# A change to a kernel

A Trainium2 kernel in raw Bass. Each change is traced through the code before it is run; then its result is given, and at the end why.

## The inputs

From the reference program:

~~~python
D_MODEL = 1024
BATCH = 1
SEQ = 1024
DEPTH = 1
CHUNK = 64
S5_WIDTH = 512
S5_GROUP = 16
S5_GROUPS = S5_WIDTH // S5_GROUP
S5_STATE = 64
CONV_WIDTH = 512
CONV_K = 3
ATTN_HEADS = 8
HEAD_DIM = 64
ATTN_WIDTH = ATTN_HEADS * HEAD_DIM
Q_BLOCK = 128
N_BRANCH = 3
MIX_WIDTH = S5_WIDTH + CONV_WIDTH + ATTN_WIDTH
D_FF = 4 * D_MODEL
IN_WIDTH = S5_WIDTH + 3 * CONV_WIDTH + 3 * ATTN_WIDTH + ATTN_HEADS + N_BRANCH * D_MODEL
EPS = 1e-6
NEG_INF = -1e30
N_HEADS = 4
MIX_W = N_HEADS * HEAD_DIM
N_BRANCH_2 = 4
ATT_LEFT_CHUNKS = 8
ATT_BAND = (ATT_LEFT_CHUNKS + 1) * CHUNK
REL_MAX = 256
REL_SIZE = REL_MAX + CHUNK
NEG_BIG = -1e30
HG_BLOCK = 16
LOG_FLOOR = 1e-30
GM_BLOCK = 128
GM_GROUPS = N_HEADS
GM_GROUP_W = MIX_W // GM_GROUPS
CONV_W = 4
LRU_C = 8.0
FFN_HIDDEN = ((8 * D_MODEL // 3 + 255) // 256) * 256
IN_SIZES = [MIX_W] * 11 + [N_BRANCH_2 * D_MODEL]
IN_COLS = sum(IN_SIZES)
_first_inputs = second_inputs
_narrow_inputs = second_inputs
def setup_inputs(seed=0):
    out = dict(first_inputs(seed))
    for name, value in second_inputs(seed + 1).items():
        if name != "x":
            out[name + "_2"] = value
    return out
def setup_inputs(seed=0):
    import zlib
    import numpy as np
    out = dict(_drawn_inputs(seed))
    spreads = {}
    factors = {'b_gate': 8.0,
     's5_a_re': 8.0,
     's5_b_re': 3.307,
     's5_b_im': 3.329,
     's5_c_re': 3.293,
     's5_c_im': 3.295}
    for name, (base, spread) in spreads.items():
        noise = np.random.default_rng([zlib.crc32(name.encode()), seed]).standard_normal(out[name].shape)
        drawn = base * np.exp(spread * noise) if base else spread * noise
        out[name] = __import__('jax').numpy.asarray(drawn.astype(out[name].dtype))
    for name, factor in factors.items():
        out[name] = (out[name] * factor).astype(out[name].dtype)
    return out
~~~

## The kernel

This version passes the check below. Parts that the changes do not touch are left out, as marked.

~~~python
# ... lines 1 to 3 stand in the diff
import concourse.bass as bass
from concourse import mybir
from concourse.alu_op_type import AluOpType as ALU
P = 128
L = 1024
D = 1024
KT = D // P
HALF = 512
HD = 64
EPS = 1e-6
S5_G, S5_P, S5_H = 32, 64, 16
PAIRS = S5_G // 2
T = 8
CH = L // T
FOX_HEADS = 8
FF1 = 4096
BAND_HEADS = 4
LEFT = 512
BAND = LEFT + P
# ... lines 23 to 30 left out
AX = mybir.AxisListType
U_, X_, B_, C_, Q_, K_, V_, F_, GATE1 = 0, 4, 8, 12, 16, 20, 24, 28, 29
N1 = 53
AQ, AK, AV, BQ, BF, BI, BG, CU, CV, DX, DG, GATE2 = 0, 2, 4, 6, 8, 10, 12, 14, 16, 18, 20, 22
# ... lines 35 to 45 left out
COUNTERS = []
class Lane:
    def __init__(self, engine, sem, start):
        self.engine, self.sem = engine, sem
        self.n = start
        self.here = self.per = 0
# ... lines 52 to 54 left out
    def after(self, *marks):
        for m in marks:
            if m is not None:
                self.engine.wait_ge(m[0], m[1])
        return self.engine
    def then(self, *marks):
        return self.after((self.sem, self.n), *marks)
    def mark(self, instruction):
        instruction.then_inc(self.sem, self.unit)
        self.n = self.n + self.unit
        self.here += self.unit
        return (self.sem, self.n)
    def last(self):
        return (self.sem, self.n)
    def turn_ago(self, mark):
        return (self.sem, mark[1] - self.per)
class Count(Lane):
    def __init__(self, sem, unit=16):
        self.sem, self.unit = sem, unit
        COUNTERS.append(self)
        self.n = self.here = self.per = 0
@contextmanager
def loop(nc, turns, per):
    start = {c: c.n for c in per}
    fixed = {c: c.n for c in COUNTERS if c not in per}
    with nc.Fori(0, turns) as i:
# ... lines 81 to 83 left out
        assert all(c.here == per[c] for c in per), [(c.sem.name, c.here) for c in per]
        assert all(c.n is fixed[c] for c in fixed), [c.sem.name for c in fixed if c.n is not fixed[c]]
# ... lines 86 to 91 left out
def _build(nc, ctx, t, out):
    def sb(at, name, shape, dt=F32, line=LINE):
        fill = -(-(-nc.sbuf_base // 32) * 32) % line // 4
        if 4 * math.prod(shape[1:]) >= line and fill:
            at.enter_context(nc.sbuf_tensor(name + "_fill", [P, fill], F32))
        return at.enter_context(nc.sbuf_tensor(name, shape, dt))
    def sem(name):
        return ctx.enter_context(nc.semaphore(name))
    def scratch(name, shape):
        return nc.dram_tensor(name, shape, F32, kind="Internal").ap()
    proj1, proj2 = scratch("proj1", (N1, P, L)), scratch("proj2", (N2, P, L))
    mixed1 = scratch("mixed1", (12, P, L))
    mixed2 = scratch("mixed2", (8, P, L))
    x0, x1, x2, x3 = (scratch(n, (KT, P, L)) for n in ("x0", "x1", "x2", "x3"))
    fox_cum = scratch("fox_cum", (FOX_HEADS, L))
    fox_log = scratch("fox_log", (P, L * FOX_HEADS // P))
    s5_u = scratch("s5_u", (4 * P, T, CH))
    V = Lane(nc.vector, sem("vector"), 1024)
    A = Lane(nc.scalar, sem("scalar"), 1024)
    G = Lane(nc.gpsimd, sem("gpsimd"), 1024)
    PE = Lane(nc.tensor, sem("tensor"), 1024)
    load = Count(sem("load"))
    store = Count(sem("store"))
    loads = [Count(sem(f"load{n}")) for n in range(2)]
    stores = [Count(sem(f"store{n}")) for n in range(2)]
    outs = [Count(sem(f"out{n}")) for n in range(2)]
    x_in_sem = [Count(sem(f"x_in{n}")) for n in range(KT)]
    u_in = [Count(sem(f"u_in{n}")) for n in range(4)]
    s5_in = Count(sem("s5_in"))
    dl_in = Count(sem("dl_in"))
# ... lines 122 to 128 stand in the diff
    SP = nc.sync
    background = []
    class Woven:
        def __init__(self, tiles, n_tiles, points):
            self.tiles, self.n_tiles, self.points = tiles, n_tiles, points
            self.done = self.passed = 0
            self.base, self.ahead, self.aim = 0, 0.0, n_tiles
        def __enter__(self):
            background.append(self)
            return self
        def point(self, n):
            self.passed += n
            self.upto(self.base + int((self.aim - self.base) * min(self.passed, self.points) / self.points))
        def again(self, points, kept=0):
            self.base, self.passed, self.points, self.aim = self.done, 0, points, self.n_tiles - kept
        def beside(self, us):
            self.ahead += us / TILE_US
            whole = int(self.ahead)
            self.ahead -= whole
            self.upto(self.done + whole)
        def whole(self):
            self.upto(self.done + (1 - self.done) % KT)
        def upto(self, n):
            while self.done < min(n, self.n_tiles):
                next(self.tiles)
# ... lines 154 to 160 left out
    def point(n=1):
        for b in background:
            b.point(n)
# ... lines 164 to 172 left out
    ident = sb(ctx, "ident", [P, P])
    causal = sb(ctx, "causal", [P, P])
# ... lines 175 to 179 left out
    wide = ctx.enter_context(nc.psum_tensor("wide", [P, L], F32))
    bank = [ctx.enter_context(nc.psum_tensor(f"bank{i}", [P, HALF], F32)) for i in (6, 7)]
# ... lines 182 to 185 left out
        at = VEC[name][0]
# ... lines 187 to 189 left out
    G.mark(G.then().affine_select(out=ident[:], in_=ident[:], compare_op=ALU.not_equal, fill=1.0, base=0,
                                  pattern=[[-1, P]], channel_multiplier=1))
    G.mark(G.then().memset(causal[:], 0.0))
    G.mark(G.then().affine_select(out=causal[:], in_=causal[:], compare_op=ALU.is_ge, fill=-1e30, base=0,
                                  pattern=[[-1, P]], channel_multiplier=1))
# ... lines 195 to 197 left out
    s_split = sem("split")
# ... lines 199 to 202 left out
    def split_unit(b, slot, fills, pieces=1):
        nc.scalar.wait_ge(s_raw[slot], 16 * fills)
        nc.scalar.wait_ge(s_mm, b + 1)
        nc.scalar.copy(whi[:, slot, :], raw[:, slot, :]).then_inc(s_whi, 1)
        nc.gpsimd.wait_ge(s_whi, b + 3)
        n = KT * P // pieces
        for at in range(0, KT * P, n):
# ... lines 210 to 212 left out
    def fetch_unit(b, slot):
        if not (isinstance(b, int) and b < 2):
            SP.wait_ge(s_split, b + 1)
        SP.dma_start(raw[:, slot, :], t["stream"][b]).then_inc(s_raw[slot], 16)
# ... lines 217 to 221 left out
    def products(i, base, per_turn, n_out, tiles, rhs, evict, ahead=False):
        packed = n_out * tiles == 8 * per_turn
        for o in range(n_out):
            at = (used["blocks"] + o) % 2
            reads, out_pair = pair_read[at], pair[at]
            for k in range(tiles):
                n = o * tiles + k if packed else 8 * o + k
                w, slot = n % 8, (base + n // 8) % 2
# ... lines 230 to 252 left out
    def stage(turns, per_turn, n_out, tiles, rhs, evict, per=None, ahead=False):
# ... lines 254 to 270 left out
    pair_read = [Count(sem(f"pair_read{n}"), 1) for n in range(2)]
# ... lines 272 to 291 left out
    def spread_inv_sqrt(rstd, scale, mark, g=1, rows=False, between=None):
# ... lines 293 to 316 left out
        def __init__(self, tiles, rhs, split=False, final=False):
# ... lines 318 to 322 left out
        def tile(self, o, h, k):
            b = self.base + o
            slot, half = b % 2, slice(h * HALF, (h + 1) * HALF)
            reads, out = pair_read[self.pairs[o]], pair[self.pairs[o]][:, half]
            if not self.begun:
                self.begun = True
                if not self.split:
                    split_unit(b + 1, 1 - slot, (b + 1) // 2 + 1, 4 if b else 1)
                if not self.final:
                    fetch_unit(b + 3, 1 - slot)
            if k == 0 and h == 0:
                nc.tensor.wait_ge(s_split, b + 3)
                nc.tensor.wait_ge(reads.sem, reads.n)
            hi, lo = self.rhs(o, k)
            w_hi, w_lo = (x[:, slot, k * P:(k + 1) * P] for x in (whi, wlo))
            for n_pass, (wt, a) in enumerate(((w_hi, hi), (w_hi, lo), (w_lo, hi))):
                last = nc.tensor.matmul(out, wt, a[:, half], start=k == 0 and n_pass == 0,
                                        stop=k == self.tiles - 1 and n_pass == 2)
            if k == self.tiles - 1:
                if h == 0:
                    self.ready[o, h] = PE.mark(last)
                else:
                    last.then_inc(s_mm, 1)
                    self.ready[o, h] = (s_mm, b + 3)
                    if o == 0 and not self.final:
                        split_unit(b + 2, slot, b // 2 + 2, 4)
                        fetch_unit(b + 4, slot)
# ... lines 350 to 359 left out
    def half_root(n, ps, scale, mark, rows=None):
# ... lines 361 to 377 left out
    def bridge(tail, tail_evict, y, squares, x, x_ready, sq, gain, out_dram, next_gain, head=None, head_evict=None,
               last_square=None):
        halves = [slice(h * HALF, (h + 1) * HALF) for h in range(2)]
# ... lines 381 to 397 left out
        added, split, done = {}, {}, {0: [], 1: []}
        lag = (2, KT)
        def add(h, k):
            yk, half = y[:, k, halves[h]], halves[h]
            if not next_gain:
                scaled = V.mark(V.after(y_scale[h], x_ready[k]).scalar_tensor_tensor(yk, yk, col(gain, k), bank[h][:],
                                                                                     ALU.mult, ALU.mult))
                if k in (0, 2, 4, 6):
                    added[h, k] = G.mark(G.after(scaled, x_ready[k]).tensor_tensor(yk, yk, x(k)[:, half], ALU.add))
                else:
                    added[h, k] = V.mark(V.then().tensor_tensor(yk, yk, x(k)[:, half], ALU.add))
                SP.wait_ge(*added[h, k])
                stores[k % 2].mark(SP.dma_start(out_dram[k][:, half], yk))
                return
            V.mark(V.after(y_scale[h]).tensor_tensor(yk, yk, bank[h][:], ALU.mult))
            added[h, k] = V.mark(V.then(x_ready[k]).scalar_tensor_tensor(yk, yk, col(gain, k), x(k)[:, half],
                                                                        ALU.mult, ALU.add))
            if h:
                SP.wait_ge(*added[1, k])
                stores[k % 2].mark(SP.dma_start(out_dram[k], y[:, k, :]))
        def step(h, k):
# ... lines 419 to 428 left out
            free = (done[h][k - 2],) if k > 1 else (done[0][-1], summed) if h else ()
            a = A.mark(A.after(*free).activation(sq(h, k % 2), yk, ACT.Square))
            PE.after(split[h, k])
            head.tile(0, h, k)
            if k >= lag[h]:
                head.tile(1, h, k - lag[h])
# ... lines 435 to 449 left out
        if next_gain:
            for k in range(KT - lag[0], KT):
                head.tile(1, 0, k)
# ... lines 453 to 461 left out
        if next_gain:
            for k in range(KT - lag[1], KT):
                head.tile(1, 1, k)
# ... lines 465 to 477 left out
    def to_dram(dst, row, buf, n=2):
        def evict(i, o, psum, ready, read):
            slot = o % 2
            stored = outs[slot].last()
            done = read(V.after(ready, stored).tensor_tensor(buf[:, slot, :], psum[:], rs[:], ALU.mult))
# ... lines 483 to 496 left out
    def transposes(dst, src, n, width, src_mark, rows=P, free=None, between=None, after=None):
        done = free
        for j0 in range(0, n, 4):
            m = min(4, n - j0)
            if between:
                between()
            PE.after(src_mark, done)
            for j in range(m):
                dst_j = bank[0][:, j * width:(j + 1) * width]
                if rows == P:
                    last = nc.tensor.transpose(dst_j, src(j0 + j), ident[:])
                else:
                    last = nc.tensor.matmul(dst_j, src(j0 + j), ident[0:rows, 0:rows], start=True, stop=True)
            ready = PE.mark(last)
            done = A.mark(A.after(ready).copy(dst[:, j0:j0 + m, :], bank[0][:, 0:m * width]
                                              .rearrange("p (j n) -> p j n", j=m)))
            if after:
                after()
        return done
    def short_conv(at, stored):
        xin, gb, gc = (sb(at, "cv" + n, [P, L]) for n in "xbc")
        y = gc
        convolved = []
        def fetch(i):
            for row in (X_, B_, C_):
                SP.wait_ge(*stored[row + i])
            if i:
                SP.wait_ge(*convolved[i - 1])
                SP.wait_ge(*stores[1].last())
            for buf, row in ((xin, X_), (gb, B_), (gc, C_)):
                loads[0].mark(SP.dma_start(buf[:], proj1[i + row]))
        def tile(i):
            arrived = loads[0].last()
# ... lines 530 to 700 stand in the diff
            G.mark(G.then().memset(edge[0:64, LEFT + 64:], -1e30))
# ... lines 702 to 719 stand in the diff
            bb = sb(keep, "s5_b", [P, 4, PAIRS, S5_H])
            cc = sb(keep, "s5_c", [P, 2, PAIRS, S5_H])
            dg = sb(keep, "s5_dg", [S5_H, S5_G])
            pw = sb(keep, "s5_pw", [P, 2, PAIRS, T + 1])
            tm = sb(keep, "s5_tm", [P, 16, PAIRS])
            row = sb(keep, "s5_row", [P, 2, CH])
# ... lines 726 to 729 left out
            lre, dt, ang, turn, mag, cos, sin = r[0:7]
# ... lines 731 to 733 left out
            def ts(o, x, s1, op, s2=None, op2=None):
                if op2 is None:
# ... lines 736 to 739 left out
            def cmul(ore, oim, xre, xim, yre, yim, t0, t1):
                yield tt(t0, xre, yre, ALU.mult)
                yield tt(t1, xim, yim, ALU.mult)
                yield tt(ore, t0, t1, ALU.subtract)
                yield tt(t0, xre, yim, ALU.mult)
                yield tt(t1, xim, yre, ALU.mult)
# ... lines 746 to 810 left out
            with ExitStack() as at:
# ... lines 812 to 814 left out
                arrived = [x_in_sem[k].mark((nc.scalar if k < 4 else SP).dma_start(x[:, k, :], x_in[k])) for k in range(KT)]
# ... lines 816 to 818 left out
                halves = [slice(h * HALF, (h + 1) * HALF) for h in range(2)]
# ... lines 820 to 825 left out
                for k in range(KT):
                    g = col("g_pre_mix", k)
                    a = A.mark(A.after(arrived[k]).activation(act_hi[:, k, :], x[:, k, :], ACT.Copy, scale=g))
                    split = V.mark(V.after(a).scalar_tensor_tensor(act_lo[:, k, :], x[:, k, :], g,
# ... lines 830 to 893 left out
            def chunks(n):
                SP.wait_ge(*stored[U_ + n])
# ... lines 896 to 996 left out
            copied = [None, None]
# ... lines 998 to 1025 left out
            SP.wait_ge(*stored[F_])
# ... lines 1027 to 1112 left out
    def hgrn_constants(at):
        masks = sb(at, "hg_mask", [P, LEVELS, P // 2])
        reset = sb(at, "hg_reset", [P, L])
        heads = sb(at, "hg_heads", [P, P])
        lb = sb(at, "hg_lb", [P, 3, 2])
        def beside(head):
            if head == 2:
                x, oml, tmp = lb[:, 0, :], lb[:, 1, :], lb[:, 2, :]
                logits = vec[:, VEC["lb"][0]:VEC["lb"][0] + 2]
                v = V.mark(nc.vector.tensor_tensor(x, logits, logits, ALU.subtract))
                a = A.mark(A.after(v).activation(x, x, ACT.Exp))
                V.mark(V.after(a).reciprocal(tmp, x))
                V.mark(V.then().tensor_tensor(tmp, tmp, x, ALU.mult))
                V.mark(V.then().tensor_tensor(x, tmp, tmp, ALU.subtract))
                V.mark(V.then().tensor_scalar(oml, x, -1.0, 1.0, ALU.mult, ALU.add))
            for n in range(max(0, 3 * head - 3), min(3 * head, LEVELS)):
                w = P >> (n + 1)
                m = masks[:, n, :].rearrange("p (a w) -> p a w", w=w)
                G.mark(G.then().memset(masks[:, n, :], 1.0))
                G.mark(G.then().affine_select(out=m, in_=m, compare_op=ALU.is_ge, fill=0.0, base=0,
                                              pattern=[[-2 * w, P // (2 * w)], [0, w]], channel_multiplier=1))
                G.mark(G.then().affine_select(out=m, in_=m, compare_op=ALU.is_ge, fill=0.0, base=w - 1,
                                              pattern=[[2 * w, P // (2 * w)], [0, w]], channel_multiplier=-1))
            if head == 3:
                G.mark(G.then().memset(reset[:], 1.0))
                G.mark(G.then().memset(reset[:].rearrange("p (a b) -> p a b", b=P)[:, :, 0:1], 0.0))
                G.mark(G.then().memset(heads[:], 0.0))
# ... lines 1140 to 1145 stand in the diff
        masks, reset, heads, lb = constants
        band_read, band_out = [V.last(), A.last(), PE.last(), *(s.last() for s in bias_load)], stores[0].last()
        with ExitStack() as at:
            sets = [[sb(at, f"hg_{n}0", [P, L]) for n in ("q", "v", "g", "k", "b")]]
            f, e, qd, o = (sb(at, "hg_" + n, [P, L]) for n in ("f", "e", "qd", "o"))
            t0, t1, part = sb(at, "hg_t0", [P, 2, NT, 2, P // 2]), sb(at, "hg_t1", [P, 2, L]), sb(at, "hg_pt", [P, 2, HALF])
            sc, vt = sb(at, "hg_sc", [P, NT, 2, P]), sb(at, "hg_vt", [P, 2, NT, P])
            sets.append([sb(at, f"hg_{n}1", [P, L]) for n in ("q", "v", "g", "k", "b")])
            st = sb(at, "hg_st", [P, NT + 1, P])
            dec = sb(at, "hg_dec", [P, NT])
# ... lines 1156 to 1158 left out
            kt, kd = t1[:, 0, :].rearrange("p (n m) -> p n m", n=NT), t1[:, 1, :]
            banks = ((wide[:, 0:HALF], wide[:, HALF:L]), (bank[0][:], bank[1][:]))
            bank_read = [[band_read[0], band_read[0]], [band_read[0], band_read[0]]]
            G.mark(G.then().memset(st[:], 0.0))
# ... lines 1163 to 1165 left out
            def fetch(i):
                if i:
                    SP.wait_ge(*band_out)
                for buf, row in zip((f, *sets[i][0:4]), (BF, BQ, BI, BG)):
                    SP.wait_ge(*stored[row + i])
                    hg_in[i].mark(SP.dma_start(buf[:], proj2[row + i]))
# ... lines 1172 to 1194 left out
            def levels(i):
# ... lines 1196 to 1206 left out
                def factors(n, exps):
                    w, sl = P >> (n + 1), n % 2
                    q4, k4, e4, t4 = (split_at(x, n) for x in (q[:], kf[:], e[:], t1[:, sl, :]))
                    V.then(exps, zeroed, done.get((n - 2, 1)))
                    for h in range(2):
                        rows = slice(h * HD, (h + 1) * HD)
# ... lines 1213 to 1216 left out
                def scores(n):
                    sl = n % 2
                    for j in range(2):
                        PE.after(factored[n], bank_read[sl][j])
                        for m in range(4):
                            x = 4 * j + m
                            last = nc.tensor.matmul(banks[sl][j][:, m * P:(m + 1) * P], t1[:, sl, x * P:(x + 1) * P],
                                                    t0[:, sl, x, :, :].rearrange("p h n -> p (h n)"), start=True, stop=True)
                        done[n, j] = PE.mark(last)
                def masked(n):
                    w = P >> (n + 1)
                    for h in range(2):
                        mask = masks[:, n, :].unsqueeze(1).to_broadcast([P, NT, P // 2])
# ... lines 1230 to 1236 left out
                exps = exponents(0)
                own = V.mark(V.then(stored_o).tensor_tensor(o[:], q[:], kf[:], ALU.mult))
                factors(0, exps)
                point(4)
                for n in range(LEVELS):
                    scores(n)
                    if n + 1 < LEVELS:
                        exps = exponents(n + 1)
# ... lines 1245 to 1271 left out
            def state(i, exps):
# ... lines 1273 to 1338 left out
    def gmlp_lru(ops, stored, freed):
# ... lines 1340 to 1342 left out
        for row in range(CU, GATE2):
            SP.wait_ge(*stored[row])
# ... lines 1345 to 1351 left out
        NT = L // P
        u, v = sb(at, "gm_u", [P, 2, L]), sb(at, "gm_v", [P, 2, L])
        rstd = sb(at, "gm_r", [P, L])
        vt = sb(at, "gm_vt", [P, 2, NT, P])
# ... lines 1356 to 1408 left out
        for mark in freed:
# ... lines 1410 to 1421 left out
        convolved, read = [], None
# ... lines 1423 to 1489 left out
    def merge(ops, proj, gate_row, branches, gate_bias, gates, m, parts, stored, rows_stored, late_splits):
        tiles = 12 // branches if branches == 3 else 2
        n_out = KT * branches
        fetched, opened = {}, {}
# ... lines 1494 to 1507 left out
        def evict(i, o, psum, ready, read):
# ... lines 1509 to 1512 left out
            if br == 0:
                done = read(V.then(ready, opened[o]).tensor_tensor(m, g, psum[:], ALU.mult))
            else:
                free = (G.sem, G.n - (branches == 4 and br > 1))
                done = read(V.then(ready, opened[o], free).tensor_tensor(part, g, psum[:], ALU.mult))
# ... lines 1518 to 1538 left out
    mixed_in = [Count(sem(f"mixed_in{n}")) for n in range(12)]
    gate_in = [Count(sem(f"gate_in{n}")) for n in range(4)]
# ... lines 1541 to 1567 left out
        stage(3, 2, 2, KT, rhs, evict, per={A: 2, G: 2}, ahead=True)
        last_square = []
        bridge(TwoBlocks(KT, act_rhs, split=True), tail_evict, y, squares, lambda k: late.hl[:, k, :].bitcast(F32), x_ready,
               late.square_row, gain, out_dram, next_gain, TwoBlocks(KT, act_rhs), head_evict, last_square)
    def first_hidden(late, gated):
# ... lines 1573 to 1588 left out
        free = ()
        return swiglu if gated else relu2
    def mlp(late, x_dram, gain, out_dram, next_gain, groups, gated, head_evict=None):
# ... lines 1592 to 1611 left out
        for n, tiles in enumerate(groups):
# ... lines 1613 to 1624 left out
            def evict(i, o, psum, ready, read, n=n, final=final):
# ... lines 1626 to 1628 left out
                else:
                    done = read(V.after(ready).tensor_tensor(dst, dst, psum[:], ALU.add))
# ... lines 1631 to 1643 left out
            stage(3 if final else 4, 2, 2, tiles, hidden_rhs, evict, per={A: 2, G: 2} if final else None,
                  ahead=final)
# ... lines 1646 to 1662 left out
    with ExitStack() as at:
        buf = sb(at, "p1", [P, 2, L])
        rows = [F_] + [U_ + n for n in range(4)] + [Q_ + n for n in range(12)]
        rows += [row + n for n in range(4) for row in (X_, B_, C_)] + [GATE1 + n for n in range(24)]
        rows = rows[3:]
        n = len(rows)
        stored = {}
# ... lines 1670 to 1676 left out
        def evict_u(n, slot, psum, ready, read):
            v = read(V.after(ready, outs[slot].last()).tensor_tensor(
                buf[:, slot, :].rearrange("p (j m) -> p j m", j=T), psum[:].rearrange("p (m j) -> p j m", j=T),
                rs[:].rearrange("p (m j) -> p j m", j=T), ALU.mult))
            SP.wait_ge(*v)
            outs[slot].mark(SP.dma_start(s5_u.rearrange("(n p) j m -> n p (j m)", p=P)[n], buf[:, slot, :]))
        def evict_row(o, half, psum, ready, read):
            v = read(V.after(ready).tensor_tensor(buf[:, o, half], psum, rs[:, half], ALU.mult))
            if half.start:
                SP.wait_ge(*v)
                outs[o].mark(SP.dma_start(proj1[F_], buf[:, o, :]))
        def evict_u_half(o, half, psum, ready, read):
            m = slice(half.start // T, half.stop // T)
            v = read(V.after(ready).tensor_tensor(buf[:, o, :].rearrange("p (j m) -> p j m", j=T)[:, :, m],
                                                  psum.rearrange("p (m j) -> p j m", j=T),
# ... lines 1692 to 1695 left out
        def evict_third(staged, ready):
            v = V.mark(V.after(ready).tensor_tensor(staged.rearrange("p (j m) -> p j m", j=T),
                                                    wide[:].rearrange("p (m j) -> p j m", j=T),
                                                    rs[:].rearrange("p (m j) -> p j m", j=T), ALU.mult))
            SP.wait_ge(*v)
            return store.mark(SP.dma_start(s5_u.rearrange("(n p) j m -> n p (j m)", p=P)[1], staged))
        first_two = TwoBlocks(KT, act_rhs)
# ... lines 1703 to 1709 stand in the diff
            w.upto(w.done + 1)
            weighed, normalised, mixed_out = PE.last(), V.last(), stores[0].last()
            for r in range(12):
                ops.load(r, mixed1[r], into=8 + r if r < 4 else None, *{0: (weighed, A.last(), stores[1].last()), 9: (normalised, mixed_out)}.get(r, ()))
            gates = [gates1[:, 0, :], gates1[:, 1, :], buf[:, 0, :]]
            for r in range(4):
# ... lines 1716 to 1718 left out
            merging = merge(ops, proj1, GATE1, 3, "b_gate", gates, buf[:, 1, :], [rs[:], rs[:]],
                            [(stored[GATE1 + 8 * br], outs[0].last()) for br in range(3)],
                            lambda: [s.last() for s in outs], {0: (8, 12)})
            next(merging)
            ops.split(4, 8)
        advance(n, n)
        next(merging)
    with ExitStack() as at:
# ... lines 1727 to 1729 left out
        mlp(late, x1, "g_post_mlp", x2, "norm_mix_pre", (8, 8, 8, 8), False, first_rows(proj2, AQ, late.x))
        barrier()
    with ExitStack() as at:
        buf = sb(at, "p2", [P, 2, L])
        stored = {row: outs[row - AQ].last() for row in (AQ, AQ + 1)}
        rows = [AK, AV, AK + 1, AV + 1, *range(BQ, N2)]
        def evict(i, o, psum, ready, read):
            to_dram(proj2, rows[o] - o, buf)(i, o, psum, ready, read)
            stored[rows[o]] = outs[o % 2].last()
        with Woven(products(0, used["units"], 52, 52, KT, act_rhs, evict), 52 * KT, 1) as w:
# ... lines 1740 to 1746 stand in the diff
            ops = Operands(at, 8, "m2")
            w.again(84)
            gmlp_lru(ops, stored, freed)
            gates2 = sb(at, "m2g", [P, 4, L])
            merging = merge(ops, proj2, GATE2, 4, None, [gates2[:, n, :] for n in range(4)], buf[:, 0, :], [rs[:], buf[:, 1, :]],
                            [(V.last(), A.last()), (), (), [s.last() for s in outs]], lambda: [s.last() for s in outs], {})
            next(merging)
        advance(52, 52)
        next(merging)
# ... lines 1756 to 1768 left out
def _stream(x):
# ... lines 1770 to 1774 left out
    parts = [_tiles(f), w[U_:U_ + 1], w[U_ + 2:X_], w[Q_:F_], *conv, _tiles(w_in[:, n_f + FOX_HEADS:])]
# ... lines 1776 to 1790 left out
    tiles = np.concatenate([p.reshape(-1, P, P) for p in parts] + [np.zeros((8, P, P), np.float32)])
    return _units(tiles)
def _lay_out(x):
    def cols(v):
        return v.reshape(-1, P).T
    pairs = lambda v: v.reshape(PAIRS, P).T
# ... lines 1797 to 1845 left out
~~~

## The check

Each version is built for the chip and then run in the instruction-level simulator with its race detector on. The run must end, and the outputs must be finite and agree with the reference within bounds. A version can fail by a data race, a semaphore race, a deadlock, NaN or inf, wrong values, a read of memory that it has not written, or a refusal by the build. The simulator fills memory that was never written with NaN and refuses most reads of bytes that still belong to an earlier tile.

## Change 1, to the kernel above

~~~diff
--- before.py
+++ after.py
@@ -1,3 +1,4 @@
+import itertools
 import math
 from contextlib import ExitStack, contextmanager
 import numpy as np
@@ -122,7 +123,8 @@
     lru_in = Count(sem("lru_in"))
     hg_in = [Count(sem(f"hg_in{n}")) for n in range(2)]
     glu_in = [Count(sem(f"glu_in{n}")) for n in range(2)]
-    qk_in = Count(sem("qk_in"))
+    qk_in = [Count(sem(f"qk_in{n}")) for n in range(2)]
+    own_in = [Count(sem(f"own_in{n}")) for n in range(2)]
     v_in = Count(sem("v_in"))
     x0_out = Count(sem("x0_out"))
     bias_load = [Count(sem(f"bias{n}")) for n in range(2)]
@@ -530,171 +532,199 @@
             def w(tap):
                 return vec[:, bass.ds(i + (VEC["conv_w"][0] + tap * 4), 1)]
             V.mark(V.after(arrived).tensor_tensor(xin[:], gc[:], xin[:], ALU.mult))
+            yield
             V.mark(V.then().tensor_scalar(y[:], xin[:], w(2), None, ALU.mult))
             for back in (1, 2):
+                yield
                 V.mark(V.then().scalar_tensor_tensor(y[:, back:], xin[:, :L - back], w(2 - back), y[:, back:],
                                                      ALU.mult, ALU.add))
+            yield
             v = V.mark(V.then().tensor_tensor(y[:], y[:], gb[:], ALU.mult))
             convolved.append(v)
             SP.wait_ge(*v)
             stores[1].mark(SP.dma_start(mixed1[i + 4], y[:]))
+            yield
         def beside(head):
             if 2 <= head < 6:
-                tile(head - 2)
+                yield from tile(head - 2)
             if 1 <= head < 5:
                 fetch(head - 1)
         return beside
-    def attention(heads, tiles, src, rows, stored, mixed, row0, head_bias, add_bias, name, beside=None, first_queue=nc.sync):
+    def attention(pairs, tiles, src, rows, stored, mixed, row0, head_bias, name, beside, first_queue=nc.sync):
         entered, settled = [x.last() for x in (V, A, G, PE, load, store, *loads)], [x.last() for x in stores]
         for engine in (nc.vector, nc.scalar, nc.gpsimd, nc.sync):
             for m in entered:
                 engine.wait_ge(*m)
         NT = L // P
-        halves = src.rearrange("b (h p) n -> (b h) p n", h=2)
         with ExitStack() as at:
-            raw_qk, raw_v = sb(at, name + "x", [P, 2, L]), sb(at, name + "v", [P, L])
-            qh, ql, ks = (sb(at, name + n, [P, 2, L], F32R) for n in ("qh", "ql", "ks"))
-            vt = sb(at, name + "vt", [P, 2, NT, P])
-            bias, bias_in, bias_fixed = head_bias(at)
-            keys = [(k1 - k0) // P for q0, k0, k1 in tiles]
-            s, pe = sb(at, name + "s", [P, 3, L]), sb(at, name + "pe", [P, sum(keys), P])
-            pt, o, st = sb(at, name + "pt", [P, NT, P]), sb(at, name + "o", [P, L]), sb(at, name + "st", [P, 3, 2])
-            arrived, bias_ready, split, scores, biased, values_in, weighed = {}, {}, {}, {}, {}, {}, {}
-            v_read = {}
-            def fetch(h):
-                queue = SP if h else first_queue
-                if h:
-                    SP.wait_ge(*split[h - 1])
+            qk, raw_v = sb(at, name + "x", [P, 2, 2, L]), sb(at, name + "v", [P, L])
+            vt = sb(at, name + "vt", [P, NT, P])
+            bias_first, bias_ahead, add_bias = head_bias(at)
+            s, pt = sb(at, name + "s", [P, 2, 2, L]), sb(at, name + "pt", [P, 2, NT, P])
+            o, st = sb(at, name + "o", [P, L]), sb(at, name + "st", [P, 2, 2, 2])
+            arrived, scored, v_read, copied, turned, weighed, out_in = {}, {}, {}, {}, {}, {}, {}
+            state = {"bank": None, "o_read": None, "scores_read": None}
+            def fetch(i):
+                queue = SP if i else first_queue
                 for n in range(3):
-                    queue.wait_ge(*stored[rows[n] + h // 2])
+                    queue.wait_ge(*stored[rows[n] + i])
+                if i > 1:
+                    SP.wait_ge(*scored[i - 2])
                 for n in range(2):
-                    for half in range(2):
-                        arrived[h] = qk_in.mark(queue.dma_start(raw_qk[half * HD:(half + 1) * HD, n, :],
-                                                             halves[h + 2 * rows[n]]))
-                if h % 2 == 0:
-                    if h:
-                        SP.wait_ge(*v_read[h - 2])
-                    v_in.mark(queue.dma_start(raw_v[:], src[h // 2 + rows[2]]))
-                if h > 1:
-                    SP.wait_ge(*biased[h - 2])
-                bias_in(h)
-            def prepare(h):
-                sl = h % 2
-                a_q = A.mark(A.after(arrived[h], scores.get(h - 2)).copy(qh[:, sl, :], raw_qk[:, 0, :]))
-                a_k = A.mark(nc.scalar.copy(ks[:, sl, :], raw_qk[:, 1, :]))
-                V.mark(V.after(a_q).tensor_tensor(ql[:, sl, :], raw_qk[:, 0, :], qh[:, sl, :].bitcast(F32), ALU.subtract))
-                split[h] = V.mark(V.after(a_k).tensor_tensor(ks[HD:P, sl, :], raw_qk[HD:P, 1, :],
-                                                             ks[HD:P, sl, :].bitcast(F32), ALU.subtract))
-                bias_ready[h] = bias_fixed(h)
-            def values(h, copied):
-                slot = h // 2 % 2
+                    arrived[i] = qk_in[i % 2].mark(queue.dma_start(qk[:, i % 2, n, :], src[i + rows[n]]))
+                if i:
+                    SP.wait_ge(*v_read[i - 1])
+                v_in.mark(queue.dma_start(raw_v[:], src[i + rows[2]]))
+            def values(i):
                 for j0 in (0, 4):
-                    PE.after(v_in.last(), copied, *(() if h else entered))
-                    for j in range(4):
-                        last = nc.tensor.transpose(bank[0][:, j * P:(j + 1) * P], raw_v[:, (j0 + j) * P:(j0 + j + 1) * P],
+                    PE.after(v_in.last(), state["bank"], *(() if i else entered))
+                    for j in range(j0, j0 + 4):
+                        last = nc.tensor.transpose(bank[0][:, (j - j0) * P:(j - j0 + 1) * P], raw_v[:, j * P:(j + 1) * P],
                                                    ident[:])
-                    ready = PE.mark(last)
-                    v_read[h] = ready
-                    copied = A.mark(A.after(ready, weighed.get(h - 3)).copy(
-                        vt[:, slot, j0:j0 + 4, :], bank[0][:].rearrange("p (j n) -> p j n", j=4)))
-                    if j0 == 0:
-                        point()
-                values_in[h] = values_in[h + 1] = copied
-                return copied
-            pv_done, turned, state = {}, [], {"copied": None, "o_read": None, "scores_read": None}
-            def scaled(t, h, n, k0, nk, e):
-                sum_, w = st[:, t % 3, 1:2], nk * P
-                v = V.mark(V.after(e).reciprocal(sum_, sum_))
-                return A.mark(A.after(v).activation(s[:, t % 3, 0:w], s[:, t % 3, 0:w], ACT.Copy, scale=sum_))
-            def turn(t, h, n, k0, nk, e):
-                few, even = nk <= 4, pe[:, sum(keys[:n]):sum(keys[:n + 1]), :]
-                point((1.5 if few else 1) + (2 if n == 0 else 0))
-                if t == 0:
-                    PE.after(*settled)
-                state["copied"] = transposes(pt[:, 0:nk, :] if h % 2 else even, lambda j: s[:, t % 3, j * P:(j + 1) * P], nk, P,
-                                             e, free=state["copied"], after=lambda: point(1.5 if few else 1))
-                turned.append(state["copied"])
-                if h % 2 == 0:
+                    v_read[i] = PE.mark(last)
+                    copied[i] = state["bank"] = A.mark(A.after(v_read[i], weighed.get(i - 1)).copy(
+                        vt[:, j0:j0 + 4, :], bank[0][:].rearrange("p (j n) -> p j n", j=4)))
                     point(0.5)
-                    return
-                PE.after(state["copied"], values_in[h], state["o_read"])
+            def scores(i, n, c):
+                q0, k0, k1 = tiles[n]
+                w = min(HALF, k1 - k0 - c)
+                PE.after(arrived[i], state["scores_read"])
+                for x in range(2):
+                    head = slice(x * HD, (x + 1) * HD)
+                    last = nc.tensor.matmul(wide[:, x * HALF:x * HALF + w], qk[head, i % 2, 0, q0:q0 + P],
+                                            qk[head, i % 2, 1, k0 + c:k0 + c + w], start=True, stop=True)
+                scored[i] = ready = PE.mark(last)
+                for x in range(2):
+                    state["scores_read"] = add_bias(i, n, x, c, c + w, s[:, t % 2, x, :], wide[:, x * HALF:x * HALF + w],
+                                                    V.after(ready, turned.get(t - 2), *(settled if t < 2 else ())))
+            def turn(t, x, j0, m, ready):
+                PE.after(ready[x], state["bank"], *(settled if t == 0 else ()))
+                for j in range(m):
+                    last = nc.tensor.transpose(bank[0][:, j * P:(j + 1) * P], s[:, t % 2, x, (j0 + j) * P:(j0 + j + 1) * P],
+                                               ident[:])
+                turned[t] = PE.mark(last)
+                state["bank"] = A.mark(A.after(turned[t]).copy(
+                    pt[:, x, j0:j0 + m, :], bank[0][:, 0:m * P].rearrange("p (j n) -> p j n", j=m)))
+            def weigh(i, n):
+                q0, k0, k1 = tiles[n]
+                nk = (k1 - k0) // P
+                PE.after(state["bank"], copied[i], state["o_read"])
                 for j in range(nk):
-                    for x, p in enumerate((even, pt)):
-                        mine = slice(x * HD, (x + 1) * HD)
-                        last = nc.tensor.matmul(bank[1][mine, n % 4 * P:(n % 4 + 1) * P], vt[:, h // 2 % 2, k0 // P + j, mine],
-                                                p[:, j, :], start=j == 0, stop=j == nk - 1)
-                pv_done[t] = weighed[h] = PE.mark(last)
-            def gather(t, h, n):
-                if h % 2 == 0 or n % 4 != 3:
-                    return
-                state["o_read"] = V.mark(V.after(pv_done[t], out_in.get(h // 2 - 1)).tensor_copy(
-                    o[:, n // 4 * HALF:(n // 4 + 1) * HALF], bank[1][:]))
+                    for x in range(2):
+                        head = slice(x * HD, (x + 1) * HD)
+                        last = nc.tensor.matmul(bank[1][head, n % 4 * P:(n % 4 + 1) * P], vt[:, k0 // P + j, head],
+                                                pt[:, x, j, :], start=j == 0, stop=j == nk - 1)
+                weighed[i] = PE.mark(last)
+            def gather(i, n):
+                if n % 4 == 3:
+                    state["o_read"] = V.mark(V.after(weighed[i], out_in.get(i - 1)).tensor_copy(
+                        o[:, n // 4 * HALF:(n // 4 + 1) * HALF], bank[1][:]))
                 if n == NT - 1:
                     SP.wait_ge(*V.last())
-                    out_in[h // 2] = stores[0].mark(SP.dma_start(mixed[h // 2 + row0], o[:]))
-            out_in = {}
+                    out_in[i] = stores[0].mark(SP.dma_start(mixed[i + row0], o[:]))
+            def groups(n):
+                q0, k0, k1 = tiles[n]
+                nk = (k1 - k0) // P
+                return [(x, j0, min(4, nk - j0)) for x in range(2) for j0 in range(0, nk, 4)]
             fetch(0)
+            bias_first()
             point(5)
-            prepare(0)
-            point(2)
-            state["copied"] = values(0, None)
-            exped, ready_p = None, None
-            for t, (h, n) in enumerate((h, n) for h in range(heads) for n in range(NT)):
+            before, ready = None, None
+            for t, (i, n) in enumerate((i, n) for i in range(pairs) for n in range(NT)):
                 q0, k0, k1 = tiles[n]
-                w, sl = k1 - k0, t % 3
+                w, total = k1 - k0, 8 if k1 - k0 > HALF else 6
                 if n == 0:
-                    if h + 1 < heads:
-                        fetch(h + 1)
-                    if beside:
-                        beside(h)
-                PE.after(split[h], state["scores_read"])
-                for c in range(0, w, HALF):
-                    e = min(w, c + HALF)
-                    for q in (qh, ql):
-                        last = nc.tensor.matmul(wide[:, c:e], q[:, h % 2, q0:q0 + P], ks[:, h % 2, k0 + c:k0 + e],
-                                                start=q is qh, stop=q is ql)
-                scores[h] = ready = PE.mark(last)
-                if t == 0:
-                    point(3)
-                if ready_p:
-                    turn(*ready_p)
-                drained = ready_p
-                if exped:
-                    ready_p = (*exped[:-1], scaled(*exped))
-                sc = s[:, sl, 0:w]
-                V.after(ready, bias_ready[h], turned[t - 3] if t > 2 else None, *(settled if t == 2 else ()))
-                state["scores_read"] = add_bias(sc, wide[:, 0:w], bias[:, h % 2, :], q0, k0, k1)
-                biased[h] = V.last()
-                V.mark(V.then().reduce_max(st[:, sl, 0:1], sc, AX.X))
-                x = V.mark(V.then().tensor_scalar(st[:, sl, 0:1], st[:, sl, 0:1], -1.0, None, ALU.mult))
-                if drained:
-                    gather(*drained[0:3])
-                x = A.mark(A.after(x).activation(sc, sc, ACT.Exp, bias=st[:, sl, 0:1], accum_out=st[:, sl, 1:2]))
-                exped = (t, h, n, k0, w // P, x)
-                if n == 4 and h + 1 < heads:
-                    prepare(h + 1)
-                if n == 6 and h % 2 and h + 1 < heads:
-                    state["copied"] = values(h + 1, state["copied"])
-            turn(*ready_p)
-            gather(*ready_p[0:3])
-            ready_p = (*exped[:-1], scaled(*exped))
-            point(1)
-            turn(*ready_p)
-            gather(*ready_p[0:3])
+                    aside = itertools.chain(beside(2 * i), beside(2 * i + 1))
+                scores(i, n, 0)
+                parts = groups(before[1]) if before else [None, None]
+                exps = {}
+                for g, part in enumerate(parts):
+                    if part:
+                        turn(t - 1, *part, ready)
+                    if g == 1 and w > HALF:
+                        scores(i, n, HALF)
+                    if g == (2 if len(parts) == 4 else int(w > HALF)):
+                        for x in range(2):
+                            sc, sm = s[:, t % 2, x, 0:w], st[:, t % 2, x, 0:1]
+                            V.mark(V.then().reduce_max(sm, sc, AX.X))
+                            exps[x] = V.mark(V.then().tensor_scalar(sm, sm, -1.0, None, ALU.mult))
+                        exps[0] = A.mark(A.after(exps[0]).activation(s[:, t % 2, 0, 0:w], s[:, t % 2, 0, 0:w], ACT.Exp,
+                                                                     bias=st[:, t % 2, 0, 0:1],
+                                                                     accum_out=st[:, t % 2, 0, 1:2]))
+                        next(aside, None)
+                    point(total / len(parts))
+                if before:
+                    weigh(*before)
+                if n == 0:
+                    values(i)
+                exps[1] = A.mark(A.after(exps[1]).activation(s[:, t % 2, 1, 0:w], s[:, t % 2, 1, 0:w], ACT.Exp,
+                                                             bias=st[:, t % 2, 1, 0:1], accum_out=st[:, t % 2, 1, 1:2]))
+                ready = []
+                for x in range(2):
+                    sm = st[:, t % 2, x, 1:2]
+                    v = V.mark(V.after(exps[x]).reciprocal(sm, sm))
+                    ready.append(A.mark(A.after(v).activation(s[:, t % 2, x, 0:w], s[:, t % 2, x, 0:w], ACT.Copy, scale=sm)))
+                if before:
+                    gather(*before)
+                next(aside, None)
+                bias_ahead(i, n)
+                if n == 2 and i + 1 < pairs:
+                    fetch(i + 1)
+                before = i, n
+            for part in groups(before[1]):
+                turn(t, *part, ready)
+                point(2)
+            weigh(*before)
+            gather(*before)
     def fox(stored):
+        NT, pairs = L // P, FOX_HEADS // 2
         def head_bias(at):
-            cb = sb(at, "fx_cb", [P, 2, L])
-            def fetched(h):
-                bias_load[h % 2].mark(SP.dma_start(cb[:, h % 2, :], fox_cum[h].partition_broadcast(P)))
-            return cb, fetched, lambda h: bias_load[h % 2].last()
-        def add_bias(sc, psum, cb, q0, k0, k1):
-            v = V.mark(nc.vector.scalar_tensor_tensor(sc, psum, HD ** -0.5, cb[:, k0:k1], ALU.mult, ALU.subtract))
-            V.mark(V.then().tensor_tensor(sc[:, k1 - k0 - P:], sc[:, k1 - k0 - P:], causal[:], ALU.add))
-            return v
+            cb, own = sb(at, "fx_cb", [P, 2, L]), sb(at, "fx_own", [P, 2, L])
+            read, masked, here, edge = {}, {}, {}, slice((NT - 1) * P, L)
+            def rows(i):
+                for x in range(2):
+                    here[i] = bias_load[i % 2].mark(SP.dma_start(cb[:, x, :], fox_cum[2 * i + x].partition_broadcast(P)))
+            def own_rows(i, part, cols):
+                for x in range(2):
+                    here[i, part] = own_in[part].mark(SP.dma_start(
+                        own[:, x, cols], fox_cum[2 * i + x, cols].partition_broadcast(P)))
+            def mask(i, n):
+                block = slice(n * P, (n + 1) * P)
+                for x in range(2):
+                    masked[i, n, x] = G.mark(G.after(here[i, n // (NT - 1)]).tensor_tensor(
+                        own[:, x, block], own[:, x, block], causal[:], ALU.subtract))
+            def first():
+                own_rows(0, 0, slice(0, (NT - 1) * P))
+                own_rows(0, 1, edge)
+                rows(0)
+                mask(0, 0)
+            def ahead(i, n):
+                if n == 0 and i:
+                    SP.wait_ge(*read[i - 1, NT - 1, 1])
+                    own_rows(i, 1, edge)
+                    rows(i)
+                if n < NT - 1:
+                    mask(i, n + 1)
+                elif i + 1 < pairs:
+                    SP.wait_ge(*read[i, NT - 2, 1])
+                    own_rows(i + 1, 0, slice(0, (NT - 1) * P))
+                    mask(i + 1, 0)
+            def add(i, n, x, c, e, sc, psum, vector):
+                left, q0 = min(e, n * P), n * P
+                if left > c:
+                    v = V.mark(V.after(here[i]).scalar_tensor_tensor(sc[:, c:left], psum[:, 0:left - c], HD ** -0.5,
+                                                                     cb[:, x, c:left], ALU.mult, ALU.subtract))
+                if e > q0:
+                    v = V.mark(V.after(masked[i, n, x]).scalar_tensor_tensor(
+                        sc[:, q0:e], psum[:, q0 - c:e - c], HD ** -0.5, own[:, x, q0:e], ALU.mult, ALU.subtract))
+                read[i, n, x] = v
+                return v
+            return first, ahead, add
         with ExitStack() as at:
-            attention(FOX_HEADS, [(n * P, 0, (n + 1) * P) for n in range(8)], proj1, (Q_, K_, V_), stored, mixed1, 8,
-                      head_bias, add_bias, "fox", short_conv(at, stored), nc.scalar)
+            attention(pairs, [(n * P, 0, (n + 1) * P) for n in range(8)], proj1, (Q_, K_, V_), stored, mixed1, 8,
+                      head_bias, "fox", short_conv(at, stored), nc.scalar)
     def band(beside, stored):
+        pairs = BAND_HEADS // 2
         with ExitStack() as outer:
             edge = sb(outer, "bd_edge", [P, BAND])
             G.mark(G.then().memset(edge[:], 0.0))
@@ -702,18 +732,26 @@
             edged = G.mark(G.then().memset(edge[64:P, 0:64], -1e30))
             G.then()
             def head_bias(at):
-                rel = sb(at, "bd_rel", [P, 2, BAND])
-                def fetched(h):
-                    bias_load[h % 2].mark(SP.dma_start(rel[:, h % 2, :], t["rel"][h]))
-                def fixed(h):
-                    return V.mark(V.after(bias_load[h % 2].last(), edged).tensor_tensor(rel[:, h % 2, :], rel[:, h % 2, :],
-                                                                                        edge[:], ALU.add))
-                return rel, fetched, fixed
-            def add_bias(sc, psum, rel, q0, k0, k1):
-                off = k0 - (q0 - LEFT)
-                return V.mark(nc.vector.scalar_tensor_tensor(sc, psum, HD ** -0.5, rel[:, off:], ALU.mult, ALU.add))
-            attention(BAND_HEADS, [(n * P, max(0, n * P - LEFT), (n + 1) * P) for n in range(8)], proj2,
-                      (AQ, AK, AV), stored, mixed2, 0, head_bias, add_bias, "band", beside)
+                rel = sb(at, "bd_rel", [P, 2, 2, BAND])
+                here, whole = {}, {}
+                def edges(i):
+                    whole[i] = V.mark(V.after(here[i], edged).tensor_tensor(
+                        rel[:, i, :, :], rel[:, i, :, :], edge[:].unsqueeze(1).to_broadcast([P, 2, BAND]), ALU.add))
+                def first():
+                    for i in range(pairs):
+                        for x in range(2):
+                            here[i] = bias_load[i].mark(SP.dma_start(rel[:, i, x, :], t["rel"][2 * i + x]))
+                    edges(0)
+                def ahead(i, n):
+                    if n == 5 and i + 1 < pairs:
+                        edges(i + 1)
+                def add(i, n, x, c, e, sc, psum, vector):
+                    off = max(0, LEFT - n * P) + c
+                    return V.mark(V.after(whole[i]).scalar_tensor_tensor(
+                        sc[:, c:e], psum, HD ** -0.5, rel[:, i, x, off:off + e - c], ALU.mult, ALU.add))
+                return first, ahead, add
+            attention(pairs, [(n * P, max(0, n * P - LEFT), (n + 1) * P) for n in range(8)], proj2,
+                      (AQ, AK, AV), stored, mixed2, 0, head_bias, "band", beside)
     def s5(first_two, first_evicts, w, stored):
         RE, IM = 0, 1
         with ExitStack() as keep:
@@ -1140,6 +1178,7 @@
                 G.mark(G.then().memset(heads[0:HD, 0:HD], 1.0))
                 G.mark(G.then().memset(heads[HD:P, HD:P], 1.0))
                 G.then()
+            yield
         return (masks, reset, heads, lb), beside
     def hgrn(constants, stored):
         NT = L // P
@@ -1703,7 +1742,7 @@
         with Woven(products(0, used["units"], n, n, KT, act_rhs, evict), n * KT, 1) as w:
             s5(first_two, (evict_row, evict_u_half, evict_third), w, stored)
             w.upto(14 * KT + 1)
-            w.again(FOX_HEADS * 28 + 11, 2 * KT)
+            w.again(FOX_HEADS // 2 * 57 + 13, 2 * KT)
             fox(stored)
             ops = Operands(at, 12, "m1")
             gates1 = sb(at, "m1g", [P, 2, L])
@@ -1740,7 +1779,7 @@
             with ExitStack() as early:
                 hgrn_const, constants_beside = hgrn_constants(early)
                 w.upto(2 * KT + 1)
-                w.again(BAND_HEADS * 28 + 12, 32 * KT)
+                w.again(BAND_HEADS // 2 * 57 + 13, 32 * KT)
                 band(constants_beside, stored)
                 w.again(152, 12 * KT)
                 freed = hgrn(hgrn_const, stored)
~~~

### Trace

1. Hunks in order.
 - `itertools` is imported.
 - `qk_in` becomes two Counts, and `own_in` adds two.
 - `short_conv`'s `tile` gains yields, and its `beside` becomes a generator.
 - `attention` works on head pairs: `qk` [P,2,2,L], one-slot `vt`, `s` [P,2,2,L], `pt` [P,2,NT,P], `o`, `st`. Plain F32 matmuls go into the two halves of `wide`, transposes into `bank[0]`, the weighted sum into `bank[1]`.
 - `fox` gets `cb`, `own` and masking on GpSimd.
 - `band` gets `rel` [P,2,2,BAND].
 - `hgrn_constants`' `beside` yields once per head.
 - The two `w.again` counts change.

2. Loads. `fetch(i)` puts two DMAs on `qk_in[i % 2]`, and PE waits for the sum of both. `fetch(2)` first waits `scored[0]`, and PE had met `arrived[0]` before that. The Trainium skill warns against partial counts from two DMAs on one semaphore, but here only the full count is awaited. `values(i)` takes `v_in.last()` at n = 0, before `fetch(i+1)` at n = 2, and `fetch` waits `v_read[i - 1]`. Sound.

3. Is `wide` free at t = 0? `scores(0,0,0)` now precedes `values(0)`, where PE waits `entered`. PE waits `arrived[0]`, however, whose DMAs the first queue (Activation in `fox`, SP in `band`) issued after its own waits on `entered`. The order holds through that DMA.

4. The `s` ring.
 - The add at t waits `turned.get(t - 2)`, and `settled` for t < 2, which covers both slots.
 - `turn(t-1)` waits `ready[x]`.
 - `pt` is rewritten by ACT after `turned[t]`, a PE count above the previous `weigh`. The skill has matmuls complete in program order, so that `weigh` is over.
 - `st` maxima are rewritten by DVE two trips later, after the reciprocal waited for `exps[x]`.

5. The `parts` loop. At t = 0 there are two empty parts, w = 128, and softmax falls at g = 0. At n = 4 the previous tile has nk = 4, so there are two parts: the second scores and the softmax both fall at g = 1, in that order. At n = 5 there are four parts: scores at 1, softmax at 2. At n = 0 of the next pair there are four parts, softmax at 2, and `weigh` precedes `values(i)`, whose copy waits `weighed.get(i - 1)`. Each branch runs once.

6. PSUM. The two heads' scores use partition rows 0-63 and 64-127 but separate banks of `wide`, as the skill requires of different row tiles. In `weigh` the heads write partitions 0-63 and 64-127 of `bank[1]`, which are separate quadrants, so each `start` clears only its own bits. `o_read` guards reuse after n = 3 and n = 7.

7. `fox` values. `mask` leaves own − causal, and the score subtracts it, giving +causal. For n = 5, c = 512: columns 512-640 come from `cb`, 640-768 from `own`. `ahead(i, 0)` reloads `cb` after `read[i-1, 7, 1]`, and `add(i,0)` never touches `cb` because `left` is 0. The part-0 reload waits `read[i, 6, 1]`. Block 7 is in part 1, and `n // (NT - 1)` chooses it. These close.

8. `band` values. n = 2 gives `off` = 256 and w = 384, ending at 640. `edges(1)` at n = 5 precedes pair 1. The operand [P,2,BAND] with a step-0 middle dimension is an ordinary free-dimension pattern.

9. Generators. Pair 1 needs ten yields plus one trip for `fetch(2)`, against 16 `next` calls. In pair 0, `beside(0)` is empty, so the first `next`, at t = 0, runs `beside(1)`, that is `fetch(0)`, needing `stored[X_]`, `stored[B_]`, `stored[C_]`. Formerly this came at head 1. If `w.done` is 113 then five points give 113 + int(271·5/241) = 118, short of the 120 that end row 14, and the lookup would raise KeyError. Whether the S5 phase had already gone past 113 lies in omitted lines, so this stays possible only.

10. Points: 4·6 + 4·8 + 2·0.5 = 57 per pair, and 5 + 4·2 = 13. The counts agree.

11. Space: in units of L, 3 for conv and 17 for fox, against about 25.5 before. The total shrinks, so `o` moves. Who depends on its place?

12. In `hgrn`, `band_out` is `stores[0].last()`, the DMA reading band's `o`. Among printed lines only `if i: SP.wait_ge(*band_out)` uses it, before loading `sets[1]`. The `band_read` list holds V, A, PE and the bias loads, not that store.
 Before, from the start of `edge`: 0.625 + 2 + 1 + 6 + 2 + 1.25 + 3 + 3.75 + 1 puts `o` at about 20.6-21.6 L. Hgrn's layout is five tiles (5), f/e/qd/o (9), t0 (11), t1 (13), part (14), sc (16), vt (18), `sets[1]` (23). The old `o` lay inside `sets[1]`, exactly what that wait guards.
 Now: 0.625 + 4 + 1 + 1 + 2.5 + 4 + 2 puts `o` at about 15.1-16.1 L, give or take alignment fill. That is the end of `sc` and the start of `vt`.

13. Does anything else order hgrn's first writes of `sc` and `vt` after the store? `hg_in[0]` loads are issued on SP after the store, but the Trainium skill says DMAs through one engine or queue are not ordered, beyond this: within one queue of one SDMA engine, when a later descriptor completes, an earlier one has finished reading. A wait on `outs` by a background eviction could carry SP's later wait on `band_out` to DVE, but only after some tiles. The statements writing `sc` and `vt` are in omitted lines, so a wait there cannot be excluded; no printed one exists.

14. Fox's own `o` moves too, from about 24.5 L to 19 L, and the mixing loads wait `mixed_out` only at `r` = 9. The operand layout is omitted, so this is a second suspicion of the same kind.

15. Weighing: the attention arithmetic and its waits hold. The moved `o` store, still being read by DMA while hgrn's `sc` and `vt` are written, is the fault the printed lines best support; the early `stored[X_]` lookup would strike earlier, at build, but rests on an unseen count. The forecast is a data race, with a pass possible if omitted waits order those writes.

Verdict before the run: it fails with a data race (chance of passing: 40 in 100).

### Result

The version passed the check. It also gave the right result on a Trainium2 chip.

## Why change 1 passed

A near version failed with a data race:

~~~text
RaceCondition: Single-core race (core 0)
WRITE(foxs) without proper synchronization with prior op WRITE(foxs) which is Activation instruction #121, but this WRITE is only synchronized with Activation instructions through #120.
Prior Instruction I-2988 : ACT Activation wait:S[vector]>=1283 out=[dt.float32@foxs_set:[[4096, 128], [1, 640]], dt.float32@foxst_set+1:[[8, 128], [1, 1]]] in=[dt.float32@foxs_set:[[4096, 128], [1, 640]], dt.float32@foxst_set:[[8, 128], [1, 1]], 1, 0] func=ActivationFunctionType.Exp  update:S[scalar]++1
[cut]
~~~

From that version to this one:

~~~diff
--- before.py
+++ after.py
@@ -644,7 +644,5 @@
                     if g == 1 and w > HALF:
                         scores(i, n, HALF)
-                    if g == len(parts) - 2 or (g == 0 and len(parts) == 2):
-                        if len(parts) == 2 and w > HALF:
-                            scores(i, n, HALF)
+                    if g == (2 if len(parts) == 4 else int(w > HALF)):
                         for x in range(2):
                             sc, sm = s[:, t % 2, x, 0:w], st[:, t % 2, x, 0:1]
~~~

The easiest place to break was the order of late scores and softmax at n = 4. There w = 640, while the previous tile gives only two `parts`. `add` writes columns 512 to 639 of `s[:, t % 2, x, :]`, and Exp then rewrites all 640 in place.

The line that keeps this right is `if g == (2 if len(parts) == 4 else int(w > HALF)):`. With two parts and w > HALF, softmax falls at g = 1, below the only `scores(i, n, HALF)`. With four parts, scores fall at 1 and softmax at 2.

The near version ran softmax at g = 0 for two parts, issuing its own `scores(i, n, HALF)` first. Then `if g == 1 and w > HALF` issued the same scores again. The message's prior write is an Exp over 640 columns at offset 0 of `foxs_set`, which fits t = 4, x = 0. The later write is cut from the message, but the lines that differ change only the tiles with two parts and w > HALF, and there they add only the repeated `add` after that Exp. At n = 4 and c = 512 its waits are `ready`, `turned.get(t - 2)` and `masked`, none of them that Exp. It was synchronized with Activation only through #120, and the Exp is #121.

The rule comes from the message: two writes to the same bytes by different engines need a wait between them. This version also gave the right result on a chip.

The trace in hindsight. Step 13 claimed of a wait before `sc` and `vt` that "no printed one exists", and step 15 turned that into the forecast. The address sum does put `o` near 15.1 L, over the end of `sc` and the start of `vt`. But `own = V.mark(V.then(stored_o).tensor_tensor(o[:], q[:], kf[:], ALU.mult))` stands before the first `scores` of `levels`, and no step visited it. Only in the second round does it make DVE wait on a mark named for a store; in the first `stored_o` is None. Step 13 itself granted that a wait in the omitted lines cannot be excluded, so the printed code supported a possible hazard only. Which wait orders the store is not pinned; the passing run reports no race there.

Step 14's second suspicion did not appear either. Step 9's KeyError did not occur, and its count was short: `fetch(0)` needs X, B and C, the fifteenth to seventeenth entries of `rows`, so 137 tiles rather than 120. Step 5 was right and closed the place where the near version failed.

To carry over. When a change spreads a tile's scores and softmax over a loop of parts, run every pairing of part count and width, above all the first wide tile after a narrow one. Check that each score block is issued once and before the Exp that rewrites it in place.
